# A change to a kernel

A Trainium2 kernel in Tile. Each change is traced through the code before it is run; then its result is given, and at the end why.

## The inputs

From the reference program:

~~~python
D_MODEL = 1024
BATCH = 1
SEQ = 512
DEPTH = 2
N_MIXERS = 2
N_GLA_LAYERS = (DEPTH + 1) // 2
N_ATTN_LAYERS = DEPTH // 2
GRID_W = 64
GLA_HEADS = 4
GLA_KEY_DIM = D_MODEL // 2
GLA_VAL_DIM = D_MODEL
GLA_DK = GLA_KEY_DIM // GLA_HEADS
GLA_DV = GLA_VAL_DIM // GLA_HEADS
GLA_GATE_RANK = 16
GLA_GATE_NORMALIZER = 16.0
GLA_CHUNK = 64
GLA_IN_DIM = 2 * GLA_KEY_DIM + 2 * GLA_VAL_DIM + 2 * GLA_GATE_RANK
ATTN_HEAD_DIM = 128
ATTN_Q_HEADS = D_MODEL // ATTN_HEAD_DIM
ATTN_KV_HEADS = 2
ATTN_GROUP = ATTN_Q_HEADS // ATTN_KV_HEADS
ATTN_QKV_DIM = (ATTN_Q_HEADS + 2 * ATTN_KV_HEADS) * ATTN_HEAD_DIM
QUERY_BLOCK = 128
ROPE_THETA = 10000.0
ROPE_PAIRS_PER_AXIS = ATTN_HEAD_DIM // 4
D_FF = 2816
CONV_WIDTH = 3
NORM_EPS = 1e-6
kernel_name = 'hybrid_gla_gqa2drope_convffn_encoder'
_drawn_inputs = setup_inputs
def setup_inputs(seed: int = 0) -> dict:
    key = jax.random.key(seed)
    ks = jax.random.split(key, 20)
    nrm = lambda k, shape, s: jax.random.normal(k, shape, jnp.float32) * s
    NG, NA = N_GLA_LAYERS, N_ATTN_LAYERS
    return {
        'x': nrm(ks[0], (BATCH, SEQ, D_MODEL), 1.0),
        'norm_mix': 1.0 + nrm(ks[1], (DEPTH, D_MODEL), 0.01),
        'norm_ffn': 1.0 + nrm(ks[2], (DEPTH, D_MODEL), 0.01),
        'gla_w_in': nrm(ks[3], (NG, D_MODEL, GLA_IN_DIM), D_MODEL ** -0.5),
        'gla_w_gate_up_f': nrm(ks[4], (NG, GLA_GATE_RANK, GLA_KEY_DIM), GLA_GATE_RANK ** -0.5),
        'gla_b_gate_f': nrm(ks[5], (NG, GLA_KEY_DIM), 0.1),
        'gla_w_gate_up_b': nrm(ks[6], (NG, GLA_GATE_RANK, GLA_KEY_DIM), GLA_GATE_RANK ** -0.5),
        'gla_b_gate_b': nrm(ks[7], (NG, GLA_KEY_DIM), 0.1),
        'gla_norm': 1.0 + nrm(ks[8], (NG, GLA_DV), 0.01),
        'gla_w_out': nrm(ks[9], (NG, GLA_VAL_DIM, D_MODEL), GLA_VAL_DIM ** -0.5),
        'attn_w_qkv': nrm(ks[10], (NA, D_MODEL, ATTN_QKV_DIM), D_MODEL ** -0.5),
        'attn_q_norm': 1.0 + nrm(ks[11], (NA, ATTN_HEAD_DIM), 0.01),
        'attn_k_norm': 1.0 + nrm(ks[12], (NA, ATTN_HEAD_DIM), 0.01),
        'attn_w_out': nrm(ks[13], (NA, ATTN_Q_HEADS * ATTN_HEAD_DIM, D_MODEL),
                          (ATTN_Q_HEADS * ATTN_HEAD_DIM) ** -0.5),
        'ffn_w_up': nrm(ks[14], (DEPTH, D_MODEL, 2 * D_FF), D_MODEL ** -0.5),
        'ffn_w_conv': nrm(ks[15], (DEPTH, CONV_WIDTH, 2 * D_FF), CONV_WIDTH ** -0.5),
        'ffn_b_conv': nrm(ks[16], (DEPTH, 2 * D_FF), 0.01),
        'ffn_w_down': nrm(ks[17], (DEPTH, D_FF, D_MODEL), D_FF ** -0.5),
    }
def setup_inputs(seed=0):
    import zlib
    import numpy as np
    out = dict(_drawn_inputs(seed))
    spreads = {}
    factors = {'norm_mix': 4.313,
     'norm_ffn': 5.795,
     'gla_b_gate_f': 2.853,
     'gla_b_gate_b': 2.903,
     'gla_norm': 8.0,
     'attn_q_norm': 38.552,
     'attn_k_norm': 45.035,
     'ffn_b_conv': 16.48}
    for name, (base, spread) in spreads.items():
        noise = np.random.default_rng([zlib.crc32(name.encode()), seed]).standard_normal(out[name].shape)
        drawn = base * np.exp(spread * noise) if base else spread * noise
        out[name] = __import__('jax').numpy.asarray(drawn.astype(out[name].dtype))
    for name, factor in factors.items():
        out[name] = (out[name] * factor).astype(out[name].dtype)
    return out
~~~

## The kernel

This version passes the check below.

~~~python
from contextlib import ExitStack
import concourse.bass as bass
from concourse import mybir
from concourse._compat import with_exitstack
from concourse.masks import make_identity, make_lower_triangular
F32 = mybir.dt.float32
F32R = mybir.dt.float32r
U8 = mybir.dt.uint8
AF = mybir.ActivationFunctionType
ALU = mybir.AluOpType
P = 128
S = 512
D = 1024
KC = D // P
NT = S // P
EPS = 1e-6
GH, DK, DV = 4, 128, 256
CHUNK = 64
QH, HD = 8, 128
DFF = 2816
FC = DFF // P
N_PARTS = 4
HS_LAG = 1
GATES = ({1: 0, 2: 1, 4: 2, 5: 3, 7: 4}, {1: 5, 2: 6, 4: 7})
PC_NORM = 0
PC_BG = PC_NORM + 32
PC_QK = PC_BG + 8
PC_N = PC_QK + 4
@with_exitstack
def hybrid_encoder_kernel(
    ctx: ExitStack,
    tc,
    xT: bass.AP,
    par: bass.AP,
    conv: bass.AP,
    gla_norm: bass.AP,
    w_gate: bass.AP,
    rope: bass.AP,
    scan_mask: bass.AP,
    w_vg: bass.AP,
    w_r: bass.AP,
    w_kq: bass.AP,
    w_gout: bass.AP,
    w_akq: bass.AP,
    w_av: bass.AP,
    w_aout: bass.AP,
    w_up: bass.AP,
    w_down: bass.AP,
    out: bass.AP,
):
    nc = tc.nc
    pe, act, dve, pool, sync = nc.tensor, nc.scalar, nc.vector, nc.gpsimd, nc.sync
    mm = pe.matmul
    cp = ctx.enter_context(tc.tile_pool(name="cp", bufs=1))
    sp = ctx.enter_context(tc.tile_pool(name="sp", bufs=1))
    pp = ctx.enter_context(tc.tile_pool(name="pp", bufs=1, space=bass.MemoryType.PSUM))
    uid = [0]
    def nm(s):
        uid[0] += 1
        return f"{s}{uid[0]}"
    PS = {"acc": 2, "s": 3, "pt": 2, "po": 1}
    def bank(tag, n):
        return pp.tile([P, S], F32, tag=tag, bufs=PS[tag], name=nm(n))
    def pair(tag, bufs, dt, n):
        return sp.tile([P, 2 * S], dt, tag=tag, bufs=bufs, name=nm(n))
    def big(dt, n):
        return pair("g", 22, dt, n)
    def tmp(tag, n, w=S):
        return sp.tile([P, w], F32, tag=tag, bufs={"u": 4, "t": 6, "sq": 3}[tag], name=nm(n))
    def tiny(w, n):
        return sp.tile([P, w], F32, tag="tiny", bufs=24, name=nm(n), padded_shape=None) if False else sp.tile(
            [P, 8], F32, tag="tiny", bufs=40, name=nm(n))[:, :w]
    x = [cp.tile([P, S], F32, name=f"x{c}") for c in range(KC)]
    prm = cp.tile([P, PC_N], F32, name="prm")
    class Weights:
        def __init__(self):
            self.todo, self.made, self.raw = [], {}, {}
        def add(self, src):
            for i in range(src.shape[0]):
                self.todo += [(src, i, 0), (src, i, 1)]
        def make(self, key):
            src, i, h = key
            if h == 0 and (id(src), i) not in self.raw:
                t = sp.tile([P, 4 * S], F32, tag="raw", bufs=2, name=nm("raw"))
                sync.dma_start(t, src[i])
                self.raw[id(src), i] = t
            r = self.raw[id(src), i][:, h * 2 * S : (h + 1) * 2 * S]
            hi, lo = pair("wh", 3, F32R, "wh"), pair("wl", 3, F32R, "wl")
            self.split(hi, lo, r, 2 if src is w_vg and i < 2 else 1)
            self.made[id(src), i, h] = (hi, lo)
        def split(self, hi, lo, r, pieces):
            n = 2 * S // pieces
            for q in range(pieces):
                sl = slice(q * n, (q + 1) * n)
                act.activation(hi[:, sl], r[:, sl], AF.Copy)
                dve.tensor_tensor(lo[:, sl], r[:, sl], hi[:, sl].bitcast(F32), ALU.subtract)
        def half(self, src, n):
            key = (id(src), n // 2, n % 2)
            while key not in self.made:
                self.make(self.todo.pop(0))
            if self.todo:
                self.make(self.todo.pop(0))
            return self.made.pop(key)
    W = Weights()
    up = [w_up[i] for i in range(2)]
    down = [w_down[i] for i in range(2)]
    for a in (w_vg, w_kq, w_gout, up[0], down[0]):
        W.add(a)
    qk_order = [w_akq[i : i + 1] for i in range(w_akq.shape[0])]
    for a in qk_order[:2] + [w_av] + qk_order[2:] + [w_aout, up[1], down[1]]:
        W.add(a)
    act.dma_start(prm, par)
    raw = [sp.tile([P, 4 * S], F32, tag="raw", bufs=2, name=f"first{i}") for i in range(2)]
    for c in range(KC):
        sync.dma_start(x[c], xT[c * P : (c + 1) * P, :])
        r = slice((c % 4) * S, (c % 4 + 1) * S)
        sync.dma_start(raw[c // 4][:, r], w_vg[c // 4, :, r])
        W.raw[id(w_vg), c // 4] = raw[c // 4]
    ident = cp.tile([P, P], F32, name="ident")
    make_identity(nc, ident)
    two = tmp("u", "two")
    dve.memset(two[:, :P], 2.0 ** -5)
    dve.memset(two[:, P : 2 * P], -(2.0 ** -6))
    warm = bank("po", "warm")
    for i in range(8):
        mm(warm[:, :P], two[:, :P], two[:, P : 2 * P], start=i == 0, stop=i == 7)
    halfneg = cp.tile([P, 8], F32, name="halfneg")
    dve.tensor_copy(halfneg, warm[:, :8])
    ones = cp.tile([P, 1], F32, name="ones")
    dve.memset(ones, 1.0 / D)
    bd = cp.tile([P, 2], F32, name="bd")
    dve.memset(bd, 0.0)
    dve.memset(bd[0:64, 0:1], 1.0 / HD)
    dve.memset(bd[64:128, 1:2], 1.0 / HD)
    def rsqrt_eps(src, w, n, scale=None):
        t = tiny(w, n)
        if scale is None:
            dve.tensor_scalar(t, src, EPS, None, ALU.add)
        else:
            dve.tensor_scalar(t, src, scale, EPS, ALU.mult, ALU.add)
        r = tiny(w, n)
        pool.tensor_tensor(r, t, halfneg[:, :w], ALU.pow)
        return r
    def bcast_rows(cols):
        ps = bank("po", "bc")
        for j in range(NT):
            mm(ps[:, j * P : (j + 1) * P], cols[j], ident, start=True, stop=True)
        return ps
    class Norm:
        def __init__(self, idx):
            self.idx = idx
            self.ss = None
            self.hl = [None] * KC
            self.done = 0
        def chunk(self, c, late=False):
            w = prm[:, PC_NORM + self.idx * KC + c : PC_NORM + self.idx * KC + c + 1]
            t = pair("xhl", 8, F32R, "xhl")
            act.activation(t[:, :S], x[c], AF.Copy, scale=w)
            dve.scalar_tensor_tensor(t[:, S:], x[c], w, t[:, :S].bitcast(F32), ALU.mult, ALU.subtract)
            self.hl[c] = (t[:, :S], t[:, S:])
            if not late:
                self.square(c)
        def square(self, c):
            q = tmp("sq", "sq")
            act.activation(q, x[c], AF.Square)
            if self.ss is None:
                self.ss = q
            else:
                pool.tensor_tensor(self.ss, self.ss, q, ALU.add)
            self.done += 1
        def tokens(self):
            assert self.done == KC
            ps = bank("po", "ms")
            for j in range(NT):
                mm(ps[:, j : j + 1], self.ss[:, j * P : (j + 1) * P], ones, start=True, stop=True)
            r = rsqrt_eps(ps[:, :NT], NT, "rtok")
            self.rtok = cp.tile([P, NT], F32, name=nm("rtok"))
            dve.tensor_copy(self.rtok, r)
        def rows(self):
            b = bcast_rows([self.rtok[:, j : j + 1].to_broadcast([P, P]) for j in range(NT)])
            self.R = sp.tile([P, S], F32, tag="R", bufs=1, name=nm("R"))
            dve.tensor_copy(self.R, b)
    def mm3(ps, wh, wl, mh, ml, start, stop):
        mm(ps, wh, mh, start=start, stop=False)
        mm(ps, wh, ml, start=False, stop=False)
        mm(ps, wl, mh, start=False, stop=stop)
    def feature_steps(wh, wl, hl, ps):
        for k in range(KC):
            sl = slice(k * P, (k + 1) * P)
            mm3(ps, wh[:, sl], wl[:, sl], *hl[k], k == 0, k == KC - 1)
            yield
    def feature_tile(*a):
        for _ in feature_steps(*a):
            pass
    def token_steps(src, i0, hl, ps, width, per_half):
        for hf in range(KC // per_half):
            wh, wl = W.half(src, i0 + hf)
            for kk in range(per_half):
                k = hf * per_half + kk
                sl = slice(kk * width, (kk + 1) * width)
                for j in range(NT):
                    js = slice(j * P, (j + 1) * P)
                    xh, xl = hl[k][0][:, js], hl[k][1][:, js]
                    st, sp_ = k == 0, k == KC - 1
                    mm(ps[j][:, :width], xh, wh[:, sl], start=st, stop=False)
                    mm(ps[j][:, :width], xh, wl[:, sl], start=False, stop=False)
                    mm(ps[j][:, :width], xl, wh[:, sl], start=False, stop=sp_)
                yield
    def token_tiles(*a):
        for _ in token_steps(*a):
            pass
    def out_steps(src, hl, nxt):
        pss, ws = {}, {}
        def part(ng, ks):
            if ng not in pss:
                pss[ng] = [bank("s" if ng % 2 else "acc", "op") for _ in range(2)]
            for k in ks:
                hf, kk = divmod(k, 4)
                if (ng, hf) not in ws:
                    ws[ng, hf] = W.half(src, ng * 2 + hf)
                wh, wl = ws[ng, hf]
                for n in range(2):
                    sl = slice((kk * 2 + n) * P, (kk * 2 + n + 1) * P)
                    mm3(pss[ng][n], wh[:, sl], wl[:, sl], *hl[k], k == 0, k == KC - 1)
                yield
        def end(ng):
            for n in range(2):
                c = ng * 2 + n
                dve.tensor_tensor(x[c], x[c], pss[ng][n], ALU.add)
                if nxt is not None:
                    nxt.chunk(c)
        yield from part(0, range(6))
        yield from part(1, range(6))
        for ng in range(2):
            yield from part(ng, (6, 7))
            end(ng)
        for ng in (2, 3):
            yield from part(ng, range(KC))
            end(ng)
    def gla(norm, nxt):
        for c in range(KC):
            norm.chunk(c, late=True)
        gc = big(F32, "gconst")
        mfull = gc[:, 0 : S + 1]
        gnw = gc[:, 640 : 640 + DV]
        v = [big(F32, "v") for _ in range(NT)]
        g = [big(F32, "g") for _ in range(NT)]
        def seg(i, between=None):
            ps = [bank("acc" if j < 2 else "pt", "vg") for j in range(NT)]
            for n, _ in enumerate(token_steps(w_vg, i * 4, norm.hl, ps, S, 2)):
                if between is not None:
                    between(n)
            return ps
        def seg_out(ps, dst, h):
            for j in range(NT):
                o = dst[j][:, h * S : (h + 1) * S]
                r = norm.rtok[:, j : j + 1]
                dve.tensor_scalar(o, ps[j], r, None, ALU.mult)
        ps = seg(0)
        for c in range(KC):
            norm.square(c)
        norm.tokens()
        seg_out(ps, v, 0)
        sync.dma_start(mfull, scan_mask)
        sync.dma_start(gnw, gla_norm)
        smask = cp.tile([P, P], U8, name="smask")
        tri = gc[:, 896 : 896 + P]
        make_lower_triangular(nc, tri, val=1.0, diag=False)
        dve.tensor_copy(smask, tri)
        cw = cp.tile([P, 2 * 2 * FC * 4], F32, name="cw")
        rraw = sp.tile([P, KC * 32], F32, tag="sq", bufs=3, name="rraw")
        sync.dma_start(rraw, w_r)
        rwh = pair("wh", 3, F32R, "rwh")
        rwl = pair("wl", 3, F32R, "rwl")
        rv = rraw.rearrange("p (k o c) -> p k o c", k=KC, o=1).to_broadcast([P, KC, 4, 32])
        act.activation(rwh.rearrange("p (k o c) -> p k o c", k=KC, o=4), rv, AF.Copy)
        dve.tensor_tensor(rwl.rearrange("p (k o c) -> p k o c", k=KC, o=4), rv,
                          rwh.bitcast(F32).rearrange("p (k o c) -> p k o c", k=KC, o=4), ALU.subtract)
        graw = pair("xg", 1, F32, "graw") if False else sp.tile([P, 4 * S], F32, tag="raw", bufs=2, name="graw")
        for i in range(4):
            sync.dma_start(graw[i * 32 : (i + 1) * 32, : 2 * S], w_gate)
        gst = big(F32R, "gst")
        act.activation(gst, graw[:, : 2 * S], AF.Copy)
        dve.tensor_tensor(gst[64:128, :], graw[64:128, : 2 * S], gst[64:128, :].bitcast(F32), ALU.subtract)
        rp = bank("s", "rp")
        feature_tile(rwh, rwl, norm.hl, rp)
        norm.rows()
        rf = tmp("u", "rf")
        dve.tensor_tensor(rf, rp, norm.R, ALU.mult)
        rst = sp.tile([P, S], F32R, tag="u", bufs=4, name="rst")
        act.activation(rst, rf, AF.Copy)
        for lo in (32, 96):
            dve.tensor_tensor(rst[lo : lo + 32, :], rf[lo : lo + 32, :], rst[lo : lo + 32, :].bitcast(F32), ALU.subtract)
        EK, FQ, FK, DD = {}, {}, {}, {}
        act.preload_act_table_set("natural_log_exp_and_others")
        def gate(n):
                h, d = divmod(n, 2)
                z = bank("s", "z")
                col = (d * GH + h) * P
                mm(z, gst[:, col : col + P], rst, start=True, stop=True)
                b = prm[:, PC_BG + d * GH + h : PC_BG + d * GH + h + 1]
                a = tmp("u", "ga")
                act.activation(a, z, AF.Abs, bias=b)
                m = tmp("u", "gm")
                dve.tensor_scalar(m, z, b, 0.0, ALU.add, ALU.min)
                act.activation(a, a, AF.Exp, scale=-1.0)
                act.activation(a, a, AF.Ln, bias=1.0)
                pool.tensor_tensor(m, m, a, ALU.subtract)
                if d == 0:
                    dve.tensor_tensor_scan(a, mfull[:, 0:S], m, 0.0, ALU.mult, ALU.add)
                else:
                    dve.tensor_tensor_scan(a[:, ::-1], mfull[:, 1 : S + 1][:, ::-1], m[:, ::-1], 0.0,
                                           ALU.mult, ALU.add)
                e = big(F32, "ek")
                act.activation(e[:, :S], a, AF.Exp, scale=1.0 / 16)
                act.activation(e[:, S:], a, AF.Exp, scale=-1.0 / 16)
                tot = e[:, (63 if d == 0 else 0) : S : 64].rearrange("p (s o) -> p s o", o=2)
                fi, se = (0, 1) if d == 0 else (1, 0)
                fq, fk, dd = tiny(8, "fq"), tiny(8, "fk"), tiny(4, "dd")
                fq3 = fq.rearrange("p (s o) -> p s o", o=2)
                fk3 = fk.rearrange("p (s o) -> p s o", o=2)
                pool.memset(fq3[:, :, fi], 1.0)
                dve.tensor_copy(fq3[:, :, se], tot[:, :, fi])
                dve.tensor_copy(fk3[:, :, se], tot[:, :, se])
                dve.tensor_tensor(dd, tot[:, :, 0], tot[:, :, 1], ALU.mult)
                dve.tensor_copy(fk3[:, :, fi], dd)
                EK[h, d], FQ[h, d], FK[h, d], DD[h, d] = e, fq, fk, dd
        def some(at):
            return lambda n: gate(at[n]) if n in at else None
        seg_out(seg(1, some(GATES[0])), v, 1)
        seg_out(seg(2, some(GATES[1])), g, 0)
        seg_out(seg(3), g, 1)
        oh = [None] * KC
        def proj(h):
            kqt = big(F32, "kq")
            psk = bank("acc", "k")
            feature_tile(*W.half(w_kq, 2 * h), norm.hl, psk)
            dve.tensor_tensor(kqt[:, S:], psk, norm.R, ALU.mult)
            psq = bank("acc", "q")
            feature_tile(*W.half(w_kq, 2 * h + 1), norm.hl, psq)
            dve.scalar_tensor_tensor(kqt[:, :S], psq, DK ** -0.5, norm.R, ALU.mult, ALU.mult)
            return kqt
        def core(h, kqt, then):
            ends = []
            for d in range(2):
                e = EK[h, d]
                dve.tensor_tensor(e[:, :S], e[:, :S], kqt[:, :S], ALU.mult)
                dve.tensor_tensor(e[:, S:], e[:, S:], kqt[:, S:], ALU.mult)
                f = big(F32, "end")
                v3 = lambda t: t.rearrange("p (c t) -> p c t", t=CHUNK)
                bc = lambda t: t.rearrange("p (c o) -> p c o", o=1).to_broadcast([P, 8, CHUNK])
                dve.tensor_tensor(v3(f[:, :S]), v3(e[:, :S]), bc(FQ[h, d]), ALU.mult)
                pool.tensor_tensor(v3(f[:, S:]), v3(e[:, S:]), bc(FK[h, d]), ALU.mult)
                ends.append(f)
            at = tmp("t", "at")
            banks = []
            for d in range(2):
                e, f = EK[h, d], ends[d]
                b = bank("s", "in")
                for s in range(NT):
                    o = s * P
                    mm(b[:, o : o + P], e[:, S + o : S + o + P], e[:, o : o + P], start=True, stop=True)
                    ks, qs = (o, o + CHUNK) if d == 0 else (o + CHUNK, o)
                    pr = ks - o
                    mm(b[pr : pr + CHUNK, qs : qs + CHUNK], e[:, S + ks : S + ks + CHUNK],
                       f[:, qs : qs + CHUNK], start=True, stop=True)
                banks.append(b)
            act.activation(at, banks[0], AF.Copy)
            at3 = at.rearrange("p (s c) -> p s c", c=P)
            msk = smask.rearrange("p (o c) -> p o c", o=1).to_broadcast([P, NT, P])
            dve.copy_predicated(at3, msk, banks[1].rearrange("p (s c) -> p s c", c=P))
            if then is not None:
                then()
            st = {}
            hs = slice(h * DV, (h + 1) * DV)
            for d in range(2):
                f = ends[d]
                order = [0, 1, 2] if d == 0 else [3, 2, 1]
                kt = bank("pt", "kt")
                for i, s in enumerate(order):
                    pe.transpose(kt[:, i * P : (i + 1) * P], f[:, S + s * P : S + (s + 1) * P], ident)
                kts = tmp("t", "kts")
                act.activation(kts[:, : 3 * P], kt[:, : 3 * P], AF.Copy)
                sa = tmp("t", "sa")
                sb = tmp("t", "sb") if d == 0 else st["b"]
                st["b"] = sb
                step = 1 if d == 0 else -1
                kv = bank("s", "kv")
                kv2 = bank("po", "kv2")
                place = [kv[:, :DV], kv[:, DV:], kv2[:, :DV]]
                slot = [sa[:, :DV], sa[:, DV:], sb[:, d * DV : (d + 1) * DV]]
                for i, s in enumerate(order):
                    mm(place[i], kts[:, i * P : (i + 1) * P], v[s][:, hs], start=True, stop=True)
                act.activation(slot[0], place[0], AF.Copy)
                for i in (1, 2):
                    dve.scalar_tensor_tensor(slot[i], slot[i - 1], DD[h, d][:, order[i] : order[i] + 1],
                                             place[i], ALU.mult, ALU.add)
                for i, s in enumerate(order):
                    st[d, s + step] = slot[i]
            oss = tiny(4, "oss")
            og = []
            for s in range(NT):
                if s % 2 == 0:
                    bo = bank("s", "o")
                po = bo[:, (s % 2) * DV : (s % 2 + 1) * DV]
                parts = [(at[:, s * P : (s + 1) * P], v[s][:, hs])]
                for d in range(2):
                    if (d, s) in st:
                        parts.append((ends[d][:, s * P : (s + 1) * P], st[d, s]))
                for i, (l, r) in enumerate(parts):
                    mm(po, l, r, start=i == 0, stop=i == len(parts) - 1)
                og.append(po)
            for s in range(NT):
                junk = tmp("sq", "junk", DV)
                act.activation(junk, og[s], AF.Square, accum_out=oss[:, s : s + 1])
            ors = rsqrt_eps(oss, NT, "ors", 1.0 / DV)
            for s in range(NT):
                dve.scalar_tensor_tensor(g[s][:, hs], og[s], ors[:, s : s + 1], g[s][:, hs], ALU.mult, ALU.mult)
        def tail(h):
            for c in (2 * h, 2 * h + 1):
                tp = bank("pt", "tp")
                for s in range(NT):
                    pe.transpose(tp[:, s * P : (s + 1) * P], g[s][:, c * P : (c + 1) * P], ident)
                t = pair("xhl", 8, F32R, "oT")
                act.activation(t[:, :S], tp, AF.Copy)
                dve.tensor_tensor(t[:, S:], tp, t[:, :S].bitcast(F32), ALU.subtract)
                oh[c] = (t[:, :S], t[:, S:])
        kqt = proj(0)
        for j in range(NT):
            act.activation(g[j], g[j], AF.Silu)
            pool.tensor_tensor(g[j].rearrange("p (h c) -> p h c", c=DV), g[j].rearrange("p (h c) -> p h c", c=DV),
                               gnw.rearrange("p (o c) -> p o c", o=1).to_broadcast([P, GH, DV]), ALU.mult)
        for h in range(GH):
            nxtk = proj(h + 1) if h + 1 < GH else None
            core(h, kqt, (lambda: tail(h - 1)) if h else None)
            kqt = nxtk
        sync.dma_start(cw, conv)
        osteps = out_steps(w_gout, oh, nxt)
        for _ in range(12):
            next(osteps)
        tail(GH - 1)
        for _ in osteps:
            pass
        return cw
    def ffn(layer, norm, cw, nxt):
        hl = []
        for m in range(FC):
            res, pss = [], []
            for t in range(2):
                ps = bank("s" if t else "acc", "up")
                feature_tile(*W.half(up[layer], 2 * m + t), norm.hl, ps)
                pss.append(ps)
                if m == 0 and t == 0:
                    norm.tokens()
                elif m == 0:
                    norm.rows()
            for t in range(2):
                ps = pss[t]
                cc = ((layer * 2 + t) * FC + m) * 4
                w = lambda i: cw[:, cc + i : cc + i + 1]
                u = tmp("u", "u")
                dve.tensor_tensor(u, ps, norm.R, ALU.mult)
                y = tmp("t", "y")
                act.activation(y, u, AF.Identity, scale=w(1), bias=w(3))
                dve.scalar_tensor_tensor(y[:, 1:], u[:, : S - 1], w(0), y[:, 1:], ALU.mult, ALU.add)
                dve.scalar_tensor_tensor(y[:, : S - 1], u[:, 1:], w(2), y[:, : S - 1], ALU.mult, ALU.add)
                res.append(y)
            act.activation(res[1], res[1], AF.Silu)
            pool.tensor_tensor(res[0], res[0], res[1], ALU.mult)
            t = big(F32R, "gu")
            act.activation(t[:, :S], res[0], AF.Copy)
            dve.tensor_tensor(t[:, S:], res[0], t[:, :S].bitcast(F32), ALU.subtract)
            hl.append((t[:, :S], t[:, S:]))
        cur = None
        for c in range(KC):
            ps = bank("acc", "dn")
            for k in range(FC):
                u = c * FC + k
                if u % 8 == 0:
                    cur = W.half(down[layer], u // 8)
                sl = slice((u % 8) * P, (u % 8 + 1) * P)
                mm3(ps, cur[0][:, sl], cur[1][:, sl], *hl[k], k == 0, k == FC - 1)
            dve.tensor_tensor(x[c], x[c], ps, ALU.add)
            if nxt is not None:
                nxt.chunk(c)
            else:
                sync.dma_start(out[c * P : (c + 1) * P, :], x[c])
    def attention(norm, nxt):
        act.preload_act_table_set("natural_log_exp_and_others")
        cs = big(F32, "rope")
        sync.dma_start(cs, rope)
        cos, sin = cs[:, :S], cs[:, S:]
        r2 = cp.tile([P, NT], F32, name="r2")
        def scale_tok(sq, extra, keep):
            ps = bank("po", "hs")
            for j in range(NT):
                mm(ps[:, 2 * j : 2 * j + 2], sq[:, j * P : (j + 1) * P], bd, start=True, stop=True)
            t = tiny(8, "hs")
            t3 = t.rearrange("p (j e) -> p j e", e=2)
            bc = lambda a: a.rearrange("p (j o) -> p j o", o=1).to_broadcast([P, NT, 2])
            dve.tensor_tensor(t3, ps[:, :8].rearrange("p (j e) -> p j e", e=2), bc(r2), ALU.mult)
            r = rsqrt_eps(t, 8, "hr")
            o = cp.tile([P, 8], F32, name=nm(keep))
            dve.scalar_tensor_tensor(o.rearrange("p (j e) -> p j e", e=2), r.rearrange("p (j e) -> p j e", e=2),
                                     extra, bc(norm.rtok), ALU.mult, ALU.mult)
            return o
        def roped(i, wcol, extra, keep, tag="acc"):
            pa, pb = bank(tag, "A"), bank(tag, "B")
            yield from feature_steps(*W.half(qk_order[i], 0), norm.hl, pa)
            yield from feature_steps(*W.half(qk_order[i], 1), norm.hl, pb)
            qa, qb = tmp("sq", "qa"), tmp("sq", "qb")
            act.activation(qa, pa, AF.Square)
            act.activation(qb, pb, AF.Square)
            pool.tensor_tensor(qa, qa, qb, ALU.add)
            for _ in range(HS_LAG):
                yield
            sc = scale_tok(qa, extra, keep)
            wa, wb = prm[:, wcol : wcol + 1], prm[:, wcol + 1 : wcol + 2]
            t = [tmp("u", "rt") for _ in range(4)]
            for dst, src, w, tab in ((t[0], pa, wa, cos), (t[1], pb, wb, sin), (t[2], pa, wa, sin), (t[3], pb, wb, cos)):
                dve.scalar_tensor_tensor(dst, src, w, tab, ALU.mult, ALU.mult)
                if tag == "acc" and keep == "qsc":
                    yield
            res = []
            for e in range(2):
                r = slice(64 * e, 64 * e + 64)
                y = tmp("t", "ry")
                dve.tensor_tensor(y[0:64, :], t[0][r, :], t[1][r, :], ALU.subtract)
                pool.tensor_tensor(y[64:128, :], t[2][r, :], t[3][r, :], ALU.add)
                res.append(y)
                if tag == "acc" and keep == "qsc":
                    yield
            return res, sc
        def split(y, tile_):
            act.activation(tile_[:, :S], y, AF.Copy)
            dve.tensor_tensor(tile_[:, S:], y, tile_[:, :S].bitcast(F32), ALU.subtract)
        def whole(gen):
            while True:
                try:
                    next(gen)
                except StopIteration as e:
                    return e.value
        def kpair():
            ky, ksc = yield from roped(0, PC_QK + 2, 1.0, "ksc")
            kk = []
            for e in range(2):
                if e == 0:
                    yield
                ps = bcast_rows([ksc[:, 2 * j + e : 2 * j + e + 1].to_broadcast([P, P]) for j in range(NT)])
                dve.tensor_tensor(ky[e], ky[e], ps, ALU.mult)
                t = big(F32R, "k")
                split(ky[e], t)
                kk.append(t)
            return kk
        heads = {}
        def qpair(i, tag="acc"):
            ys, sc = yield from roped(1 + i, PC_QK, HD ** -0.5, "qsc", tag)
            for e in range(2):
                t = big(F32R, "q")
                split(ys[e], t)
                if tag == "acc" and e == 0:
                    yield
                heads[2 * i + e] = (t, sc, e)
        def run(gen, n):
            for _ in range(n):
                next(gen)
        kg, qg = kpair(), qpair(0, "s")
        run(kg, 16)
        norm.tokens()
        dve.tensor_tensor(r2, norm.rtok, norm.rtok, ALU.mult)
        run(qg, 4)
        run(kg, 1)
        run(qg, 2)
        run(kg, 1)
        run(qg, 8)
        kk = whole(kg)
        run(qg, 2)
        ps = [bank("acc" if j < 2 else "pt", "av") for j in range(NT)]
        vg2 = token_steps(w_av, 0, norm.hl, ps, 2 * HD, 4)
        run(vg2, 4)
        whole(qg)
        whole(vg2)
        vh, vl = big(F32R, "vh"), big(F32R, "vl")
        for j in range(NT):
            sl = slice(j * 256, (j + 1) * 256)
            act.activation(vh[:, sl], ps[j][:, :256], AF.Copy, scale=norm.rtok[:, j : j + 1])
            dve.scalar_tensor_tensor(vl[:, sl], ps[j][:, :256], norm.rtok[:, j : j + 1], vh[:, sl].bitcast(F32),
                                     ALU.mult, ALU.subtract)
        oh = [None] * QH
        probs, pts, pos = {}, {}, {}
        def scores(h, j):
            qt, sc, e = heads[h]
            kt = kk[h // 4]
            js = slice(j * P, (j + 1) * P)
            s = bank("s", "s")
            mm3(s, qt[:, js], qt[:, S + j * P : S + (j + 1) * P], kt[:, :S], kt[:, S:], True, True)
            scj = sc[:, 2 * j + e : 2 * j + e + 1]
            mx, nb, sm, rc = (tiny(1, n) for n in ("mx", "nb", "sm", "rc"))
            dve.reduce_max(mx, s, axis=mybir.AxisListType.X)
            dve.tensor_scalar(nb, mx, scj, -1.0, ALU.mult, ALU.mult)
            p = tmp("t", "p")
            act.activation(p, s, AF.Exp, scale=scj, bias=nb, accum_out=sm)
            dve.reciprocal(rc, sm)
            pool.tensor_scalar(p, p, rc, 1.0, ALU.mult, ALU.mult)
            probs[h, j] = p
        def turn(h, j):
            hf, i = divmod(j, 2)
            if i == 0:
                pts[h, hf] = tuple(big(F32R, n).rearrange("p (k q) -> p k q", q=256) for n in ("pth", "ptl"))
            ph3, pl3 = pts[h, hf]
            p = probs.pop((h, j))
            tp = bank("pt", "pt")
            for k in range(NT):
                pe.transpose(tp[:, k * P : (k + 1) * P], p[:, k * P : (k + 1) * P], ident)
            isl = slice(i * P, (i + 1) * P)
            tp3 = tp.rearrange("p (k q) -> p k q", q=P)
            act.activation(ph3[:, :, isl], tp3, AF.Copy)
            dve.tensor_tensor(pl3[:, :, isl], tp3, ph3[:, :, isl].bitcast(F32), ALU.subtract)
        def mix(h, hf):
            ph3, pl3 = pts.pop((h, hf))
            vo = (h // 4) * HD
            if hf == 0:
                pos[h] = bank("po", "po")
            dst = pos[h][:, hf * 256 : (hf + 1) * 256]
            for k in range(NT):
                vsl = slice(k * 256 + vo, k * 256 + vo + HD)
                mm3(dst, vh[:, vsl], vl[:, vsl], ph3[:, k, :], pl3[:, k, :], k == 0, k == NT - 1)
            if hf == 1:
                t = big(F32R, "oT") if h < 4 else pair("xhl", 8, F32R, "oT")
                split(pos[h], t)
                oh[h] = (t[:, :S], t[:, S:])
        LAG, LAG2 = 3, 5
        early = 0
        blocks = [(h, j) for h in range(QH) for j in range(NT)]
        filler = qpair(1)
        osteps = out_steps(w_aout, oh, nxt)
        for t in range(len(blocks) + LAG2):
            if t < len(blocks):
                h, j = blocks[t]
                if j == 0 and h % 2 == 0 and h:
                    whole(filler)
                    filler = qpair(h // 2 + 1) if h < 6 else None
                scores(h, j)
                if filler is not None:
                    for _ in range(4):
                        next(filler, None)
            if LAG <= t < len(blocks) + LAG:
                turn(*blocks[t - LAG])
            if t >= LAG2:
                h, j = blocks[t - LAG2]
                if j % 2 == 1:
                    mix(h, j // 2)
                    if h == 5 and j == 3:
                        early = 12
            if t >= len(blocks) - 1 and early:
                n = min(early, 3)
                run(osteps, n)
                early -= n
        run(osteps, early)
        whole(osteps)
    norms = [Norm(i) for i in range(4)]
    nxt = lambda i: norms[i] if i < N_PARTS else None
    cw = gla(norms[0], nxt(1))
    if N_PARTS > 1:
        ffn(0, norms[1], cw, nxt(2))
    if N_PARTS > 2:
        attention(norms[2], nxt(3))
    if N_PARTS > 3:
        ffn(1, norms[3], cw, None)
    else:
        for c in range(KC):
            sync.dma_start(out[c * P : (c + 1) * P, :], x[c])
def _layout(inputs):
    import numpy as np
    i = {k: np.asarray(v) for k, v in inputs.items()}
    con = np.ascontiguousarray
    a = {}
    a["xT"] = con(i["x"][0].T)
    fm = lambda w: w.reshape(-1, P).T
    q, k = i["attn_q_norm"][0], i["attn_k_norm"][0]
    dup = lambda w: np.concatenate([w, w])[:, None]
    a["par"] = con(np.concatenate(
        [fm(i["norm_mix"][0]), fm(i["norm_ffn"][0]), fm(i["norm_mix"][1]), fm(i["norm_ffn"][1]),
         fm(i["gla_b_gate_f"][0]), fm(i["gla_b_gate_b"][0]),
         dup(q[:64]), dup(q[64:]), dup(k[:64]), dup(k[64:])], axis=1))
    cv = np.concatenate([i["ffn_w_conv"], i["ffn_b_conv"][:, None, :]], axis=1)
    a["conv"] = con(cv.reshape(2, 4, 2 * FC, P).transpose(3, 0, 2, 1).reshape(P, -1))
    a["gla_norm"] = con(np.broadcast_to(i["gla_norm"][0], (P, DV)))
    wg = np.zeros((32, 1024), np.float32)
    wg[:16, :512] = i["gla_w_gate_up_f"][0]
    wg[16:, 512:] = i["gla_w_gate_up_b"][0]
    a["w_gate"] = wg
    inv = (10000.0 ** (-np.arange(32) / 32)).astype(np.float32)
    row = np.repeat(np.arange(8, dtype=np.float32), 64)
    col = np.tile(np.arange(64, dtype=np.float32), 8)
    ang = np.concatenate([row[:, None] * inv, col[:, None] * inv], axis=1).T.astype(np.float64)
    ang = np.concatenate([ang, ang])
    a["rope"] = con(np.concatenate([np.cos(ang), np.sin(ang)], axis=1).astype(np.float32))
    sm = np.ones((P, S + 1), np.float32)
    sm[:, ::CHUNK] = 0.0
    a["scan_mask"] = sm
    w = i["gla_w_in"][0]
    ks = lambda m: m.reshape(m.shape[0] // P, P, -1)
    vg = ks(w[:, 1024:3072]).reshape(2, 4, P, 4, S)
    a["w_vg"] = con(vg.transpose(3, 0, 2, 1, 4).reshape(8, P, 4 * S))
    a["w_r"] = con(ks(w[:, 3072:]).transpose(1, 0, 2).reshape(P, KC * 32))
    qk = ks(w[:, :1024]).reshape(KC, P, 2, GH, P)[:, :, ::-1]
    a["w_kq"] = con(qk.transpose(3, 1, 2, 0, 4).reshape(GH, P, 4 * S))
    def outw(m):
        return con(ks(m).reshape(KC, P, 4, 2, P).transpose(2, 1, 0, 3, 4).reshape(4, P, 4 * S))
    a["w_gout"] = outw(i["gla_w_out"][0])
    w = i["attn_w_qkv"][0]
    def halves(m):
        n = m.shape[1] // 256
        t = m.reshape(KC, P, n, 2, 2, 64)
        return t.transpose(2, 1, 4, 0, 3, 5).reshape(n, P, 4 * S)
    a["w_akq"] = con(np.concatenate([halves(w[:, 1024:1280]), halves(w[:, :1024])]))
    a["w_av"] = con(ks(w[:, 1280:]).transpose(1, 0, 2).reshape(1, P, 4 * S))
    a["w_aout"] = outw(i["attn_w_out"][0])
    up = i["ffn_w_up"].reshape(2, KC, P, 2, FC, P)
    a["w_up"] = con(up.transpose(0, 4, 2, 3, 1, 5).reshape(2, FC, P, 4 * S))
    dn = i["ffn_w_down"].reshape(2, FC, P, KC, P)
    dn = dn.transpose(0, 3, 1, 2, 4).reshape(2, KC * FC // 16, 16, P, P)
    a["w_down"] = con(dn.transpose(0, 1, 3, 2, 4).reshape(2, -1, P, 4 * S))
    return a
def kernel(**inputs):
    import numpy as _np
    import concourse.bacc as _bacc
    import concourse.tile as _tile
    from concourse import mybir as _mybir
    from concourse.bass_utils import run_bass_kernel_spmd as _run
    nc = _bacc.Bacc("TRN2", target_bir_lowering=False, num_devices=1)
    arrays, args = {}, {}
    for name, a in _layout(inputs).items():
        arrays[f"in_{name}_dram"] = a
        args[name] = nc.dram_tensor(f"in_{name}_dram", a.shape, _mybir.dt.from_np(a.dtype), kind="ExternalInput").ap()
    args["out"] = nc.dram_tensor("out_0_dram", (D, S), _mybir.dt.from_np(_np.dtype("float32")), kind="ExternalOutput").ap()
    with _tile.TileContext(nc) as tc:
        hybrid_encoder_kernel(tc, **args)
    r = _run(nc, [arrays], core_ids=[0])
    return _np.ascontiguousarray(r.results[0]["out_0_dram"].T)[None]
~~~

## The check

Each version is built for the chip and then run in the instruction-level simulator with its race detector on. The run must end, and the outputs must be finite and agree with the reference within bounds. A version can fail by a data race, a semaphore race, a deadlock, NaN or inf, wrong values, a read of memory that it has not written, or a refusal by the build. The simulator fills memory that was never written with NaN and refuses most reads of bytes that still belong to an earlier tile. Tile gives a tile its slot at its first write; tiles of one tag take their slots in the order in which the code first writes them, while other ready work may be reordered; a deadlock over slots is found when the kernel is built. The race detector takes semaphore waits and drains, with what follows from them, as order. Queue order serves between TensorE's matmuls and transposes, except in the row-tile case below; on another engine it does not order a compute instruction's write after an earlier compute instruction's read, whatever the distance. It also counts as data races, when nothing orders them, two engines on one PSUM bank and 32-partition quadrant, reads included; two matmuls from different row tiles of one tiling mode into one bank and quadrant; and two Pool instructions in which different Q7 cores both read or both write the same 16 partitions, the cores being counted from each operand's start partition. A wait on an engine's compute instruction covers its earlier compute instructions. Most reads of SBUF or PSUM bytes last written under another tensor's name are refused, padding included.

## Change 1, to the kernel above

~~~diff
--- before.py
+++ after.py
@@ -21,6 +21,8 @@
 FC = DFF // P
 N_PARTS = 4
 HS_LAG = 1
+F_STEPS = 5
+LAGS = (3, 5)
 GATES = ({1: 0, 2: 1, 4: 2, 5: 3, 7: 4}, {1: 5, 2: 6, 4: 7})
 PC_NORM = 0
 PC_BG = PC_NORM + 32
@@ -629,7 +631,7 @@
                 t = big(F32R, "oT") if h < 4 else pair("xhl", 8, F32R, "oT")
                 split(pos[h], t)
                 oh[h] = (t[:, :S], t[:, S:])
-        LAG, LAG2 = 3, 5
+        LAG, LAG2 = LAGS
         early = 0
         blocks = [(h, j) for h in range(QH) for j in range(NT)]
         filler = qpair(1)
@@ -642,7 +644,7 @@
                     filler = qpair(h // 2 + 1) if h < 6 else None
                 scores(h, j)
                 if filler is not None:
-                    for _ in range(4):
+                    for _ in range(F_STEPS):
                         next(filler, None)
             if LAG <= t < len(blocks) + LAG:
                 turn(*blocks[t - LAG])
~~~

### Trace

1. The diff, hunk by hunk.
- Hunk 1 adds `F_STEPS = 5` and `LAGS = (3, 5)`; constants only.
- Hunk 2 takes `LAG, LAG2` from `LAGS`; the values stay 3 and 5.
- Hunk 3 advances `filler` five times per block instead of four. This moves `qpair` work earlier among `scores`, `turn` and `mix`. Tags touched: PSUM "acc" (2) and "po" (1); SBUF "wh", "wl" (3), "sq" (3), "u" (4), "t" (6), "g" (22), "tiny" (40).

2. Yields of `qpair(i)` with tag "acc". Calls 1-8 write `pa`, calls 9-16 `pb`. Call 17 writes `qa`, `qb` and stops at `HS_LAG`. Call 18 runs `scale_tok` (bank "hs", tag "po") and writes `t[0]`. Calls 19-21 write `t[1..3]`. Call 22 writes `y` for e=0, call 23 `y` for e=1. Call 24 splits e=0. Call 25 sets `heads[2i]`, splits e=1, sets `heads[2i+1]` and ends.

3. Placement. A filler starts at T = 0, 8, 16 and has 8 blocks.
- Before: call n falls at T+(n-1)//4. Call 18 at T+4, calls 22-24 at T+5, call 25 at T+6.
- After: T+(n-1)//5. Calls 16-20 at T+3, calls 21-25 at T+4.
Later calls are absorbed by `next(filler, None)`. `heads` is filled before `scores` needs it at T+8. The instructions and operands are the same; only write order moves.

4. Tag "po", one slot. `mix` runs at t for block t-5 with odd j. `pos[h]` is first written at t=4h+6 (hf=0), written again and read by `split(pos[h], t)` at t=4h+8. It is live over 6-8, 10-12, 14-16, 18-20, 22-24 and so on. Within a trip the filler runs before `mix`.

5. Does "hs" land inside a live `pos`?
- Old order: t=4, 12, 20. At t=12 the filler precedes `mix(1,1)`, while `pos[1]`, begun at t=10, is live. The passing code therefore already writes "hs" between the two halves of `pos[1]`.
- New order: t=3, 11, 19. At t=11 `pos[1]` is live, at t=19 `pos[3]`.
The overlap needs tracing on its own terms.

6. Can the overlap resolve? "hs" gets the slot when `pos[1]` is released, after `mix(1,1)`, which is traced later. Ready work may be reordered, so the question is whether `mix(1,1)` depends on anything behind "hs". It needs `turn(1,2)` (t=9) and `turn(1,3)` (t=10), both traced before "hs" at t=11. Its output is `big(F32R, "oT")`, tag "g", first written after earlier "g" tiles in code order.

7. Order in tag "g". The filler's `big(F32R, "q")` does not depend on "hs" for tag "acc": `split(ys[e], t)` reads `y`, built from `t[0..3]`, from `pa`, `pb`, `cos`, `sin`. `sc` is used only in `scores`. Old order: q tiles at t=13, 14, after oT(1) at t=12. New order: both q tiles at t=12, before oT(1). So oT(1) now follows q(4), q(5), which need `y`, tag "t".

8. Order in tag "t". At t=12: `scores(3,0)` writes `p`, then `y0`, `y1`. Head 3 was finished by the first filler, so `p` needs no "hs" of t=11. Slots: with LAG 3, p(9), p(10), p(11) are unread, plus p(12), `y0`, `y1`: six of six. `y0` is released by its own split, and p(9) by `turn(2,1)`. That `turn` has i=1 and writes into `pts[2,0]`, first written at t=11, so no new "g" tile is needed. It fits.

9. Order in tag "tiny". `scale_tok` writes `t = tiny(8, "hs")` from `ps`, so it waits on the "po" slot. Later "tiny" tiles are first written after it.
- New order, "hs" at t=11: `scores(3,0)` at t=12 writes `mx`, `nb`, `sm`, `rc` after the "hs" tiny. `p` is written by `act.activation(p, s, AF.Exp, scale=scj, bias=nb, accum_out=sm)`, so p(12) needs `nb`. This corrects step 8: p(12) does wait on "hs".
- `y0` follows p(12) in tag "t"; q(4) needs `y0`; oT(1) follows q(4), q(5) in tag "g".
- `pos[1]` is released only after `split` writes oT(1), and "hs" needs that release.
The cycle: hs → tiny "hs" → `nb`(12) → p(12) → `y0` → q(4) → oT(1) → release of `pos[1]` → hs.

10. Why the old order escapes. "hs" came at t=12 after `scores(3,0)`. oT(1) at t=12 preceded the q tiles of t=13, 14 in "g", so it waited on nothing behind "hs".

11. First and last fillers. T=0: "hs" at t=3, no `pos` is live, no cycle. T=16: "hs" at t=19, q tiles at t=20 before oT(3), which is still `big` since h<4; the same cycle repeats.

12. Remaining places. "acc" and "u" free up earlier; `W.half` order is unchanged; pool sizes are unchanged; Tile generates every semaphore.

13. Weighing. No arithmetic changes. The slot cycle of step 9 follows from first-write order in "po", "tiny", "t" and "g", first around t=11-12. A deadlock over slots is found at build, before any run, so the forecast is a deadlock.

Verdict before the run: it deadlocks (chance of passing: 10 in 100).

### Result

The version deadlocked.

~~~text
DeadlockException: Deadlock detected!
Tile hs877_5095 (needed by I-5096, InstMatmult from kernel.py::499) is waiting for a slot of tag 'po' of pool 'pp' (bufs=1); all of that tag's slots are held by po868_5060.
Tile s918_5230 (needed by I-5231, InstMatmult from kernel.py::186) is waiting for a slot of tag 's' of pool 'pp' (bufs=3); all of that tag's slots are held by s889_5124, s901_5173, s910_5196.
Tile rt972_5438 (needed by I-5442, InstTensorScalarPtr from kernel.py::523) is waiting for a slot of tag 'u' of pool 'sp' (bufs=4); all of that tag's slots are held by rt882_5108, rt883_5109, rt884_5110, rt885_5111.
Tile raw1119_6058 (needed by I-6059, InstDMACopy from kernel.py::87) is waiting for a slot of tag 'raw' of pool 'sp' (bufs=2); all of that tag's slots are held by raw1091_5867, raw1103_5944.
Tile op1085_5815 (needed by I-5821, InstMatmult from kernel.py::186) is waiting for a slot of tag 'acc' of pool 'pp' (bufs=2); all of that tag's slots are held by A933_5267, B934_5268.
Tile wh1099_5896 (needed by I-5898, InstActivation from kernel.py::97) is waiting for a slot of tag 'wh' of pool 'sp' (bufs=3); all of that tag's slots are held by wh1087_5817, wh1092_5869, wh946_5335.
If the tiles on a line above must be live at the same time, raise bufs= for their tag or give some of them another tag.
  line 740, in kernel: with _tile.TileContext(nc) as tc:
~~~

## Trying a fix

Step 9 found this fault: its cycle starts where `hs877_5095` waits for the one "po" slot, held by `po868_5060`, which is `pos[1]`. The "s", "u" and "acc" lines are work stalled behind it. A repair must bring `mix(1,1)` into the trip that writes "hs", before the q tiles.

~~~diff
--- before.py
+++ after.py
@@ -23,5 +23,5 @@
 HS_LAG = 1
 F_STEPS = 5
-LAGS = (3, 5)
+LAGS = (3, 4)
 GATES = ({1: 0, 2: 1, 4: 2, 5: 3, 7: 4}, {1: 5, 2: 6, 4: 7})
 PC_NORM = 0
~~~

With LAG2 4, `mix(1,1)` and `mix(3,1)` run at t=11 and t=19, after "hs" but before the q tiles of t=12 and t=20. oT then waits on nothing behind "hs", as in the passing order. `turn` still precedes each `mix` by one trip. Tag "t" remains full at six with p(9) to p(12), `y0`, `y1`. The twelve early output steps still fit in t=31 to 34. A hidden cycle or race in the new order is the remaining risk. Chance of passing: 84 in 100.

The patched version passed the check.

The pass confirms that `LAG2` 4 removes the deadlock; the patched version was not run on a chip. It cures the fault for the check and keeps `F_STEPS = 5`, but gives up one trip of room between `turn` and `mix`. "A repair must bring `mix(1,1)` into the trip that writes "hs"" is too strong: the cycle has other edges, such as the shared "po" tag in `scale_tok`.

## Why change 1 failed

The rule that decides the case is stated in the check: a slot is given at first write, and the tiles of one tag are first written in code order. Before the change, "hs" was also written inside `pos[1]`, but in the same trip t=12 as `mix(1,1)`. That put oT(1) into "g" ahead of the q tiles of t=13 and t=14, so the release of `pos[1]` waited on nothing behind "hs".

On a chip. The build stops while the instructions are being ordered, so no program exists and nothing reaches a chip.

The trace in hindsight. Step 9 decided it, building on the placement in step 3 and the "g" order in step 7; their counts hold on recount. Step 8 was false in "so `p` needs no "hs" of t=11", which step 9 corrected. Step 1's list of touched tags leaves out "raw", which the filler reaches through `W.half` and `make`; nothing in the cycle turns on it. The result settles the doubt of steps 5-6: in the failing order the overlap of "hs" with `pos[1]` cannot resolve. The patched version keeps that overlap and passes with oT(1) ahead of the q tiles, which bears out the "g" edge. The repeat at t=19 in step 11 follows from the code, but the message does not show it. No step rested on left-out lines.

To carry over. When a change alters how fast an interleaved generator advances, recount at which trip each of its tiles is first written. For any tile that asks for a slot while all slots of its tag are held, follow the data dependences and the first-write order through every shared tag to see whether the releases it could use now lie behind the waiter.
